# A change to a kernel

A Trainium2 kernel in Tile for eight cores. Each change is traced through the code before it is run; then its result is given, and at the end why.

## The inputs

From the reference program:

~~~python
D_MODEL = 1024
BATCH = 1
SEQ = 256
DEPTH = 2
GRID_W = 64
CTX_LEN = 256
N_MOD = 9
D_FF = 2816
NA_HEADS = 8
NA_HEAD_DIM = 64
NA_WIDTH = NA_HEADS * NA_HEAD_DIM
NA_KH = 8
NA_KW = 16
POOL_WINDOWS = (2, 4, 8, 16)
POOL_GROUPS = len(POOL_WINDOWS)
POOL_WIDTH = D_MODEL - NA_WIDTH
POOL_GROUP_DIM = POOL_WIDTH // POOL_GROUPS
EVEN_IN_WIDTH = 3 * NA_WIDTH + POOL_WIDTH
EVEN_MIX_WIDTH = NA_WIDTH + POOL_WIDTH
CONV_WIDTH = D_MODEL
CONV_K = 3
N_EVEN = (DEPTH + 1) // 2
N_ODD = DEPTH // 2
RMS_EPS = 1e-6
NEG_INF = -1e30
kernel_name = "hybrid_natten_pool_shortconv_dit"
_drawn_inputs = setup_float32
def setup_float32(seed: int = 0) -> dict:
    key = jax.random.key(0)
    ks = jax.random.split(key, 18)
    D = D_MODEL
    def nrm(k, shape, s):
        return jax.random.normal(k, shape, jnp.float32) * s
    return {
        "x": nrm(ks[0], (BATCH, SEQ, D), 1.0),
        "c": nrm(ks[1], (BATCH, D), 1.0),
        "ctx": nrm(ks[2], (BATCH, CTX_LEN, D), 1.0),
        "c_ctx": nrm(ks[3], (D,), 1.0),
        "mod_w": nrm(ks[4], (DEPTH, D, N_MOD * D), 0.5 * D ** -0.5),
        "mod_b": nrm(ks[5], (DEPTH, N_MOD * D), 0.01),
        "norm_g": 1.0 + nrm(ks[6], (DEPTH, 3, D), 0.02),
        "ffn_w13": nrm(ks[7], (DEPTH, 2, D, 2 * D_FF), D ** -0.5),
        "ffn_w2": nrm(ks[8], (DEPTH, 2, D_FF, D), D_FF ** -0.5),
        "even_w_in": nrm(ks[9], (N_EVEN, D, EVEN_IN_WIDTH), D ** -0.5),
        "even_w_out": nrm(ks[10], (N_EVEN, EVEN_MIX_WIDTH, D), EVEN_MIX_WIDTH ** -0.5),
        "na_rpb": nrm(ks[11], (N_EVEN, NA_HEADS, 2 * NA_KH - 1, 2 * NA_KW - 1), 0.1),
        "pool_w": nrm(ks[12], (N_EVEN, POOL_GROUPS, POOL_GROUP_DIM, POOL_GROUP_DIM), POOL_GROUP_DIM ** -0.5),
        "pool_scale": 1.0 + nrm(ks[13], (N_EVEN, POOL_WIDTH), 0.1),
        "conv_w_in": nrm(ks[14], (N_ODD, D, 3 * CONV_WIDTH), D ** -0.5),
        "conv_w": nrm(ks[15], (N_ODD, CONV_K, CONV_WIDTH), CONV_K ** -0.5),
        "conv_w_out": nrm(ks[16], (N_ODD, CONV_WIDTH, D), CONV_WIDTH ** -0.5),
        "final_g": 1.0 + nrm(ks[17], (D,), 0.02),
    }
def setup_float32(seed=0):
    import zlib
    import numpy as np
    out = dict(_drawn_inputs(seed))
    spreads = {}
    factors = {'mod_b': 3.06, 'norm_g': 3.816, 'na_rpb': 8.0, 'final_g': 2.892}
    for name, (base, spread) in spreads.items():
        noise = np.random.default_rng([zlib.crc32(name.encode()), seed]).standard_normal(out[name].shape)
        drawn = base * np.exp(spread * noise) if base else spread * noise
        out[name] = jnp.asarray(drawn.astype(out[name].dtype))
    for name, factor in factors.items():
        out[name] = (out[name] * factor).astype(out[name].dtype)
    return out
def setup_inputs():
    return {k: jnp.asarray(v).astype(jnp.bfloat16) for k, v in setup_float32(0).items()}
~~~

## The kernel

This version passes the check below.

~~~python
import numpy as np
import ml_dtypes
from concourse import bass, mybir
BF = mybir.dt.bfloat16
F32 = mybir.dt.float32
FP = mybir.dt.float16
I32 = mybir.dt.int32
ACT = mybir.ActivationFunctionType
ALU = mybir.AluOpType
AX = mybir.AxisListType
ALL = ("core_a", "core_b", "hbm")
EPS = 1e-6
NEG = -1e30
HID = 352
MW = [128, 128, 96]
def input_shard_spec():
    return {
        "ffn_w2": (None, None, ALL, None),
        "na_rpb": (None, ALL, None, None),
        "pool_w": (None, ("core_a", "core_b"), "hbm", None),
        "pool_scale": (None, ("core_a", "core_b")),
        "conv_w": (None, None, ALL),
        "conv_w_out": (None, ALL, None),
    }
def _consts():
    ident = np.eye(128, dtype=np.float32)
    anti = ident[::-1]
    sel = np.zeros((128, 16), np.float32)
    sel[np.arange(128), np.arange(128) % 16] = 1.0
    c = np.arange(64)
    start = np.clip(c - 8, 0, 48)
    ok = (c[None, :] >= start[:, None]) & (c[None, :] < start[:, None] + 16)
    m = np.where(ok, 0.0, NEG).astype(np.float32)
    mask = np.zeros((128, 4, 64), np.float32)
    for p in range(128):
        mask[p] = m[63 - (p % 64)][None]
    a = np.zeros((4, 256, 256), np.float32)
    t = np.arange(256)
    for g, w in enumerate((2, 4, 8, 16)):
        lo = np.clip(t - w // 2, 0, 256)
        hi = np.clip(t - w // 2 + w, 0, 256)
        for i in range(256):
            a[g, lo[i]:hi[i], i] = 1.0 / (hi[i] - lo[i])
            a[g, i, i] -= 1.0
    base = np.concatenate([ident, anti, sel, mask.reshape(128, 256)], axis=1)
    return base.astype(ml_dtypes.bfloat16), a.astype(ml_dtypes.bfloat16)
def kernel(tc, ins, outs):
    nc = tc.nc
    out = outs[0]
    V, S, G, T, Q = nc.vector, nc.scalar, nc.gpsimd, nc.tensor, nc.sync
    pid = Q.partition_id()
    base_np, pool_np = _consts()
    base_c = nc.inline_tensor(base_np, name="base_const")
    pool_c = nc.inline_tensor(pool_np, name="pool_const")
    scr = nc.dram_tensor("rpb_scratch", [7, 128], BF)
    with (
        tc.sbuf_pool(name="wp", bufs=1) as wp,
        tc.sbuf_pool(name="mwp", bufs=2) as mwp,
        tc.sbuf_pool(name="cm", bufs=1) as cm,
        tc.sbuf_pool(name="wk", bufs=2) as wk,
        tc.psum_pool(name="ps", bufs=1) as pp,
    ):
        rcv = [cm.tile([128, 1024], BF, name=f"rcv{i}") for i in range(8)]
        hnb = [cm.tile([128, 8, 8, 16], FP, name=f"hn{i}") for i in range(10)]
        mdr = [cm.tile([128, 24, 2], F32, name=f"mdr{i}") for i in range(6)]
        fin = [cm.tile([128, 1024], BF, name=f"fin{i}") for i in range(2)]
        shared = [t[:] for t in rcv + hnb + mdr + fin]
        groups = [list(range(8))]
        with tc.collective(replica_groups=groups, shared_outs=shared, sems=38) as cc:
            nsem = [0]
            def bcast(dst, src, **kw):
                sem = cc.sems[nsem[0]]
                nsem[0] += 1
                inc = cc.remote_dma_broadcast_einops(dst, src, remote_sem=sem, **kw)
                cc.wait_inc(sem, inc, acquire=[dst])
            def psum(tag, shape, dt=F32):
                return pp.tile(shape, dt, name="ps_" + tag, tag=tag)
            rowsA = wk.tile([16, 128], BF, name="rowsA", bufs=1)
            Q.dma_start(out=rowsA[0:8, :], in_=ins["c"][0].rearrange("(k p) -> k p", p=128))
            S.dma_start(out=rowsA[8:16, :], in_=ins["c_ctx"][:].rearrange("(k p) -> k p", p=128))
            base = cm.tile([128, 528], BF, name="base")
            G.dma_start(out=base[:], in_=base_c[:])
            ident, anti, sel, maskc = base[:, 0:128], base[:, 128:256], base[:, 256:272], base[:, 272:528]
            identh = cm.tile([128, 128], FP, name="identh")
            V.tensor_copy(identh[:], ident)
            mwt = {}
            def load_mw(l, g, after=None):
                t = mwp.tile([128, 8, 384], BF, name="mw", tag="mw")
                v = ins["mod_w"][l].rearrange("(k p) n -> p k n", p=128)
                Q.dma_start(out=t[:], in_=v[:, :, bass.ds(pid * 384 + 3072 * g, 384)])
                mwt[l, g] = t
            load_mw(0, 0)
            xin = wk.tile([64, 1024], BF, name="xin", bufs=1)
            for c4 in range(4):
                src = ins["x"] if c4 < 2 else ins["ctx"]
                Q.dma_start(out=xin[16 * c4:16 * c4 + 16, :],
                            in_=src[0, bass.ds(pid * 16 + 128 * (c4 % 2), 16), :])
            rowsB = wk.tile([128, 128], BF, name="rowsB", bufs=1)
            S.dma_start(out=rowsB[0:72, :], in_=ins["mod_b"][0].rearrange("(k p) -> k p", p=128))
            S.dma_start(out=rowsB[72:120, :], in_=ins["norm_g"].rearrange("l g (k p) -> (l g k) p", p=128))
            S.dma_start(out=rowsB[120:128, :], in_=ins["final_g"][:].rearrange("(k p) -> k p", p=128))
            rowsC = wk.tile([76, 128], BF, name="rowsC", bufs=1)
            S.dma_start(out=rowsC[0:72, :], in_=ins["mod_b"][1].rearrange("(k p) -> k p", p=128))
            S.dma_start(out=rowsC[72:75, :], in_=ins["conv_w"][0])
            S.dma_start(out=rowsC[75:76, :], in_=ins["pool_scale"][:, :])
            w13t, w2t = {}, {}
            def load_ffn(l, i):
                t = wp.tile([128, 8, 2 * HID], BF, name=f"w13_{l}{i}")
                v = ins["ffn_w13"][l, i].rearrange("(k p) n -> p k n", p=128)
                Q.dma_start(out=t[:, :, 0:HID], in_=v[:, :, bass.ds(pid * HID, HID)])
                Q.dma_start(out=t[:, :, HID:2 * HID], in_=v[:, :, bass.ds(pid * HID + 2816, HID)])
                u = wp.tile([128, 3, 1024], BF, name=f"w2_{l}{i}")
                w = ins["ffn_w2"][l, i]
                Q.dma_start(out=u[:, 0:2, :], in_=w[0:256].rearrange("(j p) n -> p j n", p=128))
                Q.dma_start(out=u[0:96, 2, :], in_=w[256:352])
                w13t[l, i], w2t[l, i] = t, u
            ones = cm.tile([128, 128], BF, name="ones")
            V.memset(ones[:], 1.0 / 1024.0)
            pA = psum("m", [128, 16], BF)
            T.transpose(pA[:], rowsA[:], ident[0:16, 0:16])
            scf = cm.tile([128, 8, 2], F32, name="scf")
            S.activation(scf[:].rearrange("p k s -> p s k"), pA[:].rearrange("p (s k) -> p s k", s=2), ACT.Silu)
            sc = cm.tile([128, 8, 2, 2], BF, name="sc")
            V.tensor_copy(sc[:, :, 0, :], scf[:])
            V.tensor_tensor(sc[:, :, 1, :], scf[:], sc[:, :, 0, :], ALU.subtract)
            pB = psum("m", [128, 128], BF)
            T.transpose(pB[:], rowsB[:], ident)
            colB = cm.tile([128, 128], F32, name="colB")
            V.tensor_copy(colB[:], pB[:])
            pC = psum("m", [128, 76], BF)
            T.transpose(pC[:], rowsC[:], ident[0:76, 0:76])
            colC = cm.tile([128, 76], F32, name="colC")
            V.tensor_copy(colC[:], pC[:])
            gcol = lambda l, i: colB[:, 72 + (l * 3 + i) * 8:72 + (l * 3 + i) * 8 + 8]
            fg = colB[:, 120:128]
            md = {}
            def mods(l, g):
                t = mwt[l, g]
                pm = psum("m", [128, 3, 2, 2])
                for j in range(3):
                    for k in range(8):
                        T.matmul(pm[:, j], lhsT=t[:, k, j * 128:(j + 1) * 128], rhs=sc[:, k],
                                 start=k == 0, stop=k == 7)
                pay = wk.tile([128, 3, 2], F32, name="mpay", tag="mpay")
                V.tensor_copy(pay[:], pm[:, :, 0, :])
                V.tensor_tensor(pay[:], pay[:], pm[:, :, 1, :], ALU.add)
                i = l * 3 + g
                bcast(mdr[i][:], pay[:], repeat="R p j s -> S p (R j) s")
                m = cm.tile([128, 24, 2], F32, name=f"md{i}")
                bsrc = (colB if l == 0 else colC)[:, 24 * g:24 * g + 24]
                V.tensor_tensor(m[:], mdr[i][:], bsrc.unsqueeze(2).to_broadcast([128, 24, 2]), ALU.add)
                n = 2 if (l == 0 and g < 2) else 1
                gs = cm.tile([128, 2, 8], F32, name=f"gs{i}")
                for s in range(n):
                    V.scalar_tensor_tensor(gs[:, s, :], m[:, 8:16, s], 1.0, gcol(l, g), ALU.add, ALU.mult)
                gt = cm.tile([128, 2, 8], F32, name=f"gt{i}")
                for s in range(n):
                    V.tensor_scalar(gt[:, s, :], m[:, 16:24, s], 1.0 if g == 1 else 0.5, None, ALU.mult)
                md[l, g] = (gs, m, gt)
            def bk(ap):
                return ap.unsqueeze(2).to_broadcast([128, 8, 16])
            def rstd(stat, n):
                v = wk.tile([128, n], F32, name="nv", tag=f"nv{n}")
                V.tensor_scalar(v[:], stat, EPS, None, ALU.add)
                y = wk.tile([128, n], F32, name="ny", tag=f"ny{n}")
                V.tensor_scalar(y[:].bitcast(I32), v[:].bitcast(I32), -0.5, 1597463007.0, ALU.mult, ALU.add)
                for _ in range(2):
                    a = wk.tile([128, n], F32, name="na", tag=f"na{n}")
                    V.tensor_tensor(a[:], y[:], y[:], ALU.mult)
                    b = wk.tile([128, n], F32, name="nb", tag=f"nb{n}")
                    V.scalar_tensor_tensor(b[:], a[:], -0.5, v[:], ALU.mult, ALU.mult)
                    y2 = wk.tile([128, n], F32, name="ny", tag=f"ny{n}")
                    V.scalar_tensor_tensor(y2[:], b[:], 1.5, y[:], ALU.add, ALU.mult)
                    y = y2
                return y
            nh = [0]
            def send_hn(z):
                i = nh[0] % 10
                nh[0] += 1
                bcast(hnb[i][:], z, repeat="R p k t -> S p R k t")
                return hnb[i]
            def norm_send(xn, s, lg):
                sq = wk.tile([128, 8, 16], BF, name="sq", tag="sq")
                S.activation(sq[:], xn, ACT.Square)
                st = psum("st", [128, 16])
                for k in range(8):
                    T.matmul(st[:], lhsT=ones[:], rhs=sq[:, k, :], start=k == 0, stop=k == 7)
                gs, m, _ = md[lg]
                xg = wk.tile([128, 8, 16], F32, name="xg", tag="xg")
                V.tensor_tensor(xg[:], xn, bk(gs[:, s, :]), ALU.mult)
                r = rstd(st[:], 16)
                xr = wk.tile([128, 8, 16], F32, name="xr", tag="xr")
                V.tensor_tensor(xr[:], xg[:], r[:].unsqueeze(1).to_broadcast([128, 8, 16]), ALU.mult)
                z = wk.tile([128, 8, 16], FP, name="z", tag="z", bufs=4)
                V.tensor_tensor(z[:], xr[:], bk(m[:, 0:8, s]), ALU.add)
                return send_hn(z[:])
            nr = [0]
            def a2a(ysb):
                i = nr[0] % 8
                nr[0] += 1
                bcast(rcv[i][:], ysb, rearrange="R (S t) d -> S (R t) d")
                return rcv[i]
            def residual(x_old, r, gate, name):
                ps = psum("s", [128, 8, 16])
                for k in range(8):
                    T.matmul(ps[:, k, :], lhsT=r[:, k * 128:(k + 1) * 128], rhs=sel, start=True, stop=True)
                t1 = wk.tile([128, 8, 16], F32, name="t1", tag="t1")
                V.tensor_tensor(t1[:], ps[:], bk(gate), ALU.mult)
                xn = cm.tile([128, 8, 16], F32, name=name)
                V.tensor_tensor(xn[:], t1[:], x_old, ALU.add)
                return xn
            def evict_y(y0, y1):
                ysb = wk.tile([128, 1024], BF, name="ysb", tag="ysb", bufs=3)
                S.copy(ysb[:, 0:512], y0[:])
                V.tensor_copy(ysb[:, 512:1024], y1[:])
                return a2a(ysb[:])
            def ffn(hn, l, i):
                w13, w2 = w13t[l, i], w2t[l, i]
                hs = []
                for m in range(3):
                    mp = MW[m]
                    ps = psum(f"ab{m}", [128, 2, 128])
                    for ab in range(2):
                        for k in range(8):
                            T.matmul(ps[0:mp, ab, :], lhsT=w13[:, k, ab * HID + m * 128:ab * HID + m * 128 + mp],
                                     rhs=hn[:, :, k, :], start=k == 0, stop=k == 7)
                    sa = wk.tile([128, 128], F32, name="sa", tag=f"sa{m}")
                    S.activation(sa[0:mp, :], ps[0:mp, 0, :], ACT.Silu)
                    h = wk.tile([128, 128], BF, name="h", tag=f"h{m}")
                    V.tensor_tensor(h[0:mp, :], sa[0:mp, :], ps[0:mp, 1, :], ALU.mult)
                    hs.append(h)
                ys = []
                for n in range(2):
                    y = psum(f"y{n}", [128, 512])
                    for m in range(3):
                        mp = MW[m]
                        T.matmul(y[:], lhsT=hs[m][0:mp, :], rhs=w2[0:mp, m, n * 512:(n + 1) * 512],
                                 start=m == 0, stop=m == 2)
                    ys.append(y)
                return evict_y(*ys)
            mods(0, 0)
            load_ffn(0, 0)
            pX = psum("y0", [128, 8, 64], BF)
            for k in range(8):
                T.transpose(pX[:, k, :], xin[:, k * 128:(k + 1) * 128], ident[0:64, 0:64])
            xr4 = cm.tile([128, 4, 8, 16], F32, name="xr4")
            V.tensor_copy(xr4[:].rearrange("p c k t -> p k c t"), pX[:].rearrange("p k (c t) -> p k c t", c=4))
            sq4 = wk.tile([128, 4, 8, 16], BF, name="sq4", bufs=1)
            S.activation(sq4[:], xr4[:], ACT.Square)
            st4 = psum("st", [128, 64])
            for k in range(8):
                T.matmul(st4[:], lhsT=ones[:], rhs=sq4[:, :, k, :], start=k == 0, stop=k == 7)
            r4 = rstd(st4[:], 64)
            xn4 = wk.tile([128, 4, 8, 16], F32, name="xn4", bufs=1)
            V.tensor_tensor(xn4[:], xr4[:],
                            r4[:].rearrange("p (c t) -> p c t", c=4).unsqueeze(2).to_broadcast([128, 4, 8, 16]),
                            ALU.mult)
            hn0 = [None] * 4
            gs, m, _ = md[0, 0]
            for c4 in (2, 3, 0, 1):
                s = c4 // 2
                xg = wk.tile([128, 8, 16], F32, name="xg", tag="xg")
                V.tensor_tensor(xg[:], xn4[:, c4], bk(gs[:, s, :]), ALU.mult)
                z = wk.tile([128, 8, 16], FP, name="z", tag="z", bufs=4)
                V.tensor_tensor(z[:], xg[:], bk(m[:, 0:8, s]), ALU.add)
                hn0[c4] = send_hn(z[:])
            xres = [xr4[:, c4] for c4 in range(4)]
            load_mw(0, 1)
            ev = ins["even_w_in"][0].rearrange("(k p) n -> p k n", p=128)
            wqu = wp.tile([128, 8, 128], BF, name="wqu")
            wkv = wp.tile([128, 8, 128], BF, name="wkv")
            Q.dma_start(out=wkv[:, :, 0:64], in_=ev[:, :, bass.ds(pid * 64 + 512, 64)])
            Q.dma_start(out=wkv[:, :, 64:128], in_=ev[:, :, bass.ds(pid * 64 + 1024, 64)])
            Q.dma_start(out=wqu[:, :, 0:64], in_=ev[:, :, bass.ds(pid * 64, 64)])
            Q.dma_start(out=wqu[:, :, 64:128], in_=ev[:, :, bass.ds(pid * 64 + 1536, 64)])
            wcomb = wp.tile([128, 1024], BF, name="wcomb")
            Q.dma_start(out=wcomb[0:64, :], in_=ins["even_w_out"][0, bass.ds(pid * 64, 64), :])
            wop = wp.tile([128, 1024], BF, name="wop")
            pq = Q.snap(pid // 2)
            Q.dma_start(out=wop[:], in_=ins["even_w_out"][0, bass.ds(pq * 128 + 512, 128), :])
            pmat = wp.tile([128, 2, 256], BF, name="pmat")
            Q.dma_start(out=pmat[:], in_=pool_c[bass.ds(pq, 1), :, :].rearrange("o (j p) n -> p (o j) n", p=128))
            pw = wp.tile([64, 128], BF, name="pw")
            Q.dma_start(out=pw[:], in_=ins["pool_w"][0, 0])
            rrow = wk.tile([7, 128], BF, name="rrow", bufs=1)
            V.memset(rrow[:], 0.0)
            Q.dma_start(out=rrow[:, 48:79], in_=ins["na_rpb"][0, 0, 4:11, :])
            Q.dma_start(out=scr[:, :], in_=rrow[:])
            braw = wk.tile([128, 2, 4, 64], BF, name="braw", bufs=1)
            for i in range(2):
                for r2 in range(2):
                    Q.dma_start(out=braw[64 * r2:64 * r2 + 64, i],
                                in_=bass.AP(scr, (2 - 2 * i + r2) * 128, [[1, 64], [128, 4], [1, 64]]))
            bias = cm.tile([128, 2, 256], BF, name="bias")
            for i in range(2):
                V.tensor_tensor(bias[:, i, :], braw[:, i].rearrange("p a b -> p (a b)"), maskc, ALU.add)
            got = [None] * 4
            hn1 = [None] * 4
            order = (2, 3, 0, 1)
            for c4 in order:
                got[c4] = ffn(hn0[c4], 0, 0)
                if c4 == 2:
                    mods(0, 1)
                    pP = psum("m", [128, 64], BF)
                    T.transpose(pP[:], pw[:], ident[0:64, 0:64])
                    pwT = wk.tile([128, 64], BF, name="pwT", bufs=1)
                    V.tensor_scalar(pwT[:], pP[:], colC[:, 75:76], None, ALU.mult)
                    for n in range(2):
                        pW = psum("m", [128, 512])
                        T.matmul(pW[64:128, :], lhsT=pwT[:], rhs=wop[:, n * 512:(n + 1) * 512], start=True, stop=True)
                        S.copy(wcomb[64:128, n * 512:(n + 1) * 512], pW[64:128, :])
                s = c4 // 2
                xn = residual(xres[c4], got[c4], md[0, 0][2][:, s, :], f"x1_{c4}")
                xres[c4] = xn[:]
                hn1[c4] = norm_send(xn[:], s, (0, 1))
            load_mw(0, 2)
            load_ffn(0, 1)
            kvc = cm.tile([128, 2, 128], FP, name="kvc")
            pkc = psum("ab2", [128, 2, 128])
            for c in range(2):
                for k in range(8):
                    T.matmul(pkc[:, c, :], lhsT=wkv[:, k, :], rhs=hn1[2 + c][:, :, k, :], start=k == 0, stop=k == 7)
            S.copy(kvc[:], pkc[:])
            kv = cm.tile([128, 2, 128], FP, name="kv")
            qu = cm.tile([128, 2, 128], FP, name="qu")
            pk = psum("ab0", [128, 2, 128])
            pqu = psum("ab1", [128, 2, 128])
            for c in range(2):
                for k in range(8):
                    T.matmul(pk[:, c, :], lhsT=wkv[:, k, :], rhs=hn1[c][:, :, k, :], start=k == 0, stop=k == 7)
                for k in range(8):
                    T.matmul(pqu[:, c, :], lhsT=wqu[:, k, :], rhs=hn1[c][:, :, k, :], start=k == 0, stop=k == 7)
            S.copy(kv[:], pk[:])
            V.tensor_scalar(qu[0:64], pqu[0:64], 0.125, None, ALU.mult)
            V.tensor_copy(qu[64:128], pqu[64:128])
            pv = psum("m", [128, 4, 128], FP)
            for j in range(4):
                T.transpose(pv[:, j, :], (kv if j < 2 else kvc)[:, j % 2, :], identh[:])
            vt = cm.tile([128, 4, 64], FP, name="vt")
            V.tensor_copy(vt[:], pv[:, :, 64:128])
            pu = psum("st", [128, 2, 128], FP)
            for j in range(2):
                T.transpose(pu[:, j, :], qu[:, j, :], identh[:])
            ut = cm.tile([128, 2, 64], FP, name="ut")
            V.tensor_copy(ut[:], pu[:, :, 64:128])
            mix = cm.tile([128, 256], BF, name="mix")
            pd = psum("s", [128, 256])
            for j in range(2):
                T.matmul(pd[64:128, :], lhsT=ut[:, j, :], rhs=pmat[:, j, :], start=j == 0, stop=j == 1)
            S.copy(mix[64:128, :], pd[64:128, :])
            rc2 = [None, None]
            for i in range(2):
                sp = psum(f"y{i}", [128, 512])
                T.matmul(sp[:, 0:256], lhsT=qu[0:64, i, :], rhs=kv[0:64].rearrange("p c t -> p (c t)"),
                         start=True, stop=False)
                T.matmul(sp[:, 0:256], lhsT=anti, rhs=bias[:, i, :], start=False, stop=True)
                T.matmul(sp[:, 256:512], lhsT=qu[0:64, i, :], rhs=kvc[0:64].rearrange("p c t -> p (c t)"),
                         start=True, stop=True)
                nm = wk.tile([128, 1], F32, name="nm", tag="nm")
                V.reduce_max(nm[:], sp[:], AX.X, negate=True)
                pe = wk.tile([128, 512], F32, name="pe", tag="pe")
                sm = wk.tile([128, 1], F32, name="sm", tag="sm")
                S.activation(pe[:], sp[:], ACT.Exp, bias=nm[:], scale=1.0, accum_out=sm[:])
                rs = wk.tile([128, 1], F32, name="rs", tag="rs")
                V.reciprocal(rs[:], sm[:])
                pn = wk.tile([128, 512], BF, name="pn", tag="pn")
                V.tensor_scalar(pn[:], pe[:], rs[:], None, ALU.mult)
                pt = psum("m", [128, 4, 128], BF)
                for j in range(4):
                    T.transpose(pt[:, j, :], pn[:, j * 128:(j + 1) * 128], ident)
                pts = wk.tile([128, 4, 128], BF, name="pts", tag="pts")
                V.tensor_copy(pts[:], pt[:])
                po = psum("st", [128, 128])
                for j in range(4):
                    T.matmul(po[0:64, :], lhsT=vt[:, j, :], rhs=pts[:, j, :], start=j == 0, stop=j == 3)
                S.copy(mix[0:64, i * 128:(i + 1) * 128], po[0:64, :])
                ys = []
                for n in range(2):
                    y = psum(f"ab{n}", [128, 512])
                    T.matmul(y[:], lhsT=mix[:, i * 128:(i + 1) * 128], rhs=wcomb[:, n * 512:(n + 1) * 512],
                             start=True, stop=True)
                    ys.append(y)
                rc2[i] = evict_y(*ys)
            mods(0, 2)
            hn2 = [None, None]
            for c in range(2):
                xn = residual(xres[c], rc2[c], md[0, 1][2][:, 0, :], f"x2_{c}")
                xres[c] = xn[:]
                hn2[c] = norm_send(xn[:], 0, (0, 2))
            load_mw(1, 0)
            load_ffn(1, 0)
            load_mw(1, 1)
            wcv = wp.tile([128, 8, 3, 128], BF, name="wcv")
            cv = ins["conv_w_in"][0].rearrange("(k p) n -> p k n", p=128)
            for j in range(3):
                Q.dma_start(out=wcv[:, :, j, :], in_=cv[:, :, bass.ds(pid * 128 + 1024 * j, 128)])
            wco = wp.tile([128, 1024], BF, name="wco")
            Q.dma_start(out=wco[:], in_=ins["conv_w_out"][0])
            load_mw(1, 2)
            load_ffn(1, 1)
            def ffn_stage(hn, l, i, gate_lg, next_lg, tag):
                nxt = [None, None]
                for c in range(2):
                    r = ffn(hn[c], l, i)
                    xn = residual(xres[c], r, md[gate_lg][2][:, 0, :], f"{tag}_{c}")
                    xres[c] = xn[:]
                    if next_lg is not None:
                        nxt[c] = norm_send(xn[:], 0, next_lg)
                return nxt
            mods(1, 0)
            hn3 = ffn_stage(hn2, 0, 1, (0, 2), (1, 0), "x3")
            mods(1, 1)
            hn4 = ffn_stage(hn3, 1, 0, (1, 0), (1, 1), "x4")
            mods(1, 2)
            zp = cm.tile([128, 258], F32, name="zp")
            V.memset(zp[:, 0:1], 0.0)
            V.memset(zp[:, 257:258], 0.0)
            pj = [psum(f"ab{j}", [128, 2, 128]) for j in range(3)]
            cgs = cm.tile([128, 2, 128], F32, name="cgs")
            for c in range(2):
                for j in (1, 2, 0):
                    for k in range(8):
                        T.matmul(pj[j][:, c, :], lhsT=wcv[:, k, j, :], rhs=hn4[c][:, :, k, :],
                                 start=k == 0, stop=k == 7)
                S.copy(cgs[:, c], pj[1][:, c])
                V.tensor_tensor(zp[:, 1 + 128 * c:129 + 128 * c], cgs[:, c], pj[2][:, c], ALU.mult)
            hn5 = [None, None]
            rc5 = [None, None]
            for c in range(2):
                a = wk.tile([128, 128], F32, name="ca", tag="ca")
                V.tensor_scalar(a[:], zp[:, 128 * c:128 * c + 128], colC[:, 72:73], None, ALU.mult)
                b = wk.tile([128, 128], F32, name="cb", tag="cb")
                V.scalar_tensor_tensor(b[:], zp[:, 128 * c + 1:128 * c + 129], colC[:, 73:74], a[:], ALU.mult, ALU.add)
                d = wk.tile([128, 128], F32, name="cd", tag="cd")
                V.scalar_tensor_tensor(d[:], zp[:, 128 * c + 2:128 * c + 130], colC[:, 74:75], b[:], ALU.mult, ALU.add)
                e = wk.tile([128, 128], BF, name="ce", tag="ce")
                V.tensor_tensor(e[:], d[:], pj[0][:, c], ALU.mult)
                ys = []
                for n in range(2):
                    y = psum(f"y{n}", [128, 512])
                    T.matmul(y[:], lhsT=e[:], rhs=wco[:, n * 512:(n + 1) * 512], start=True, stop=True)
                    ys.append(y)
                rc5[c] = evict_y(*ys)
            for c in range(2):
                xn = residual(xres[c], rc5[c], md[1, 1][2][:, 0, :], f"x5_{c}")
                xres[c] = xn[:]
                hn5[c] = norm_send(xn[:], 0, (1, 2))
            for c in range(2):
                r = ffn(hn5[c], 1, 1)
                xn = residual(xres[c], r, md[1, 2][2][:, 0, :], f"x6_{c}")
                sq = wk.tile([128, 8, 16], BF, name="sq", tag="sq")
                S.activation(sq[:], xn[:], ACT.Square)
                st = psum("st", [128, 16])
                for k in range(8):
                    T.matmul(st[:], lhsT=ones[:], rhs=sq[:, k, :], start=k == 0, stop=k == 7)
                xg = wk.tile([128, 8, 16], F32, name="xg", tag="xg")
                V.tensor_tensor(xg[:], xn[:], bk(fg), ALU.mult)
                rr = rstd(st[:], 16)
                z = wk.tile([128, 8, 16], BF, name="zo", tag="zo")
                V.tensor_tensor(z[:], xg[:], rr[:].unsqueeze(1).to_broadcast([128, 8, 16]), ALU.mult)
                pf = psum("m", [16, 8, 128], BF)
                for k in range(8):
                    T.transpose(pf[:, k, :], z[:, k, :], ident)
                pay = wk.tile([16, 1024], BF, name="fpay", tag="fpay")
                V.tensor_copy(pay[:], pf[:].rearrange("t k p -> t (k p)"))
                bcast(fin[c][:], pay[:], repeat="R t d -> S (R t) d")
                Q.dma_start(out=out[0, 128 * c:128 * c + 128, :], in_=fin[c][:])
~~~

## The check

Each version is built for the chip and then run in the instruction-level simulator with its race detector on. The run must end, and the outputs must be finite and agree with the reference within bounds. A version can fail by a data race, a semaphore race, a deadlock, NaN or inf, wrong values, a read of memory that it has not written, or a refusal by the build. The simulator fills memory that was never written with NaN and refuses most reads of bytes that still belong to an earlier tile. Tile gives a tile its slot at its first write; tiles of one tag take their slots in the order in which the code first writes them, while other ready work may be reordered; a deadlock over slots is found when the kernel is built. The race detector takes semaphore waits and drains, with what follows from them, as order. Queue order serves between TensorE's matmuls and transposes, except in the row-tile case below; on another engine it does not order a compute instruction's write after an earlier compute instruction's read, whatever the distance. It also counts as data races, when nothing orders them, two engines on one PSUM bank and 32-partition quadrant, reads included; two matmuls from different row tiles of one tiling mode into one bank and quadrant; and two Pool instructions in which different Q7 cores both read or both write the same 16 partitions, the cores being counted from each operand's start partition. A wait on an engine's compute instruction covers its earlier compute instructions. Most reads of SBUF or PSUM bytes last written under another tensor's name are refused, padding included.

## Change 1, to the kernel above

~~~diff
--- before.py
+++ after.py
@@ -83,12 +83,21 @@
             ident, anti, sel, maskc = base[:, 0:128], base[:, 128:256], base[:, 256:272], base[:, 272:528]
             identh = cm.tile([128, 128], FP, name="identh")
             V.tensor_copy(identh[:], ident)
+            pend = []
+            def gate(inst, n=1):
+                for _ in range(n):
+                    if pend:
+                        for d in pend.pop(0)():
+                            tc.add_manual_dep(
+                                d.ins, inst.ins.name,
+                                mybir.DependencyInfo(mybir.DependencyClass.Sync, mybir.DependencyReason.DATA),
+                                reason="load window")
             mwt = {}
             def load_mw(l, g, after=None):
                 t = mwp.tile([128, 8, 384], BF, name="mw", tag="mw")
                 v = ins["mod_w"][l].rearrange("(k p) n -> p k n", p=128)
-                Q.dma_start(out=t[:], in_=v[:, :, bass.ds(pid * 384 + 3072 * g, 384)])
                 mwt[l, g] = t
+                return [Q.dma_start(out=t[:], in_=v[:, :, bass.ds(pid * 384 + 3072 * g, 384)])]
             load_mw(0, 0)
             xin = wk.tile([64, 1024], BF, name="xin", bufs=1)
             for c4 in range(4):
@@ -107,13 +116,15 @@
             def load_ffn(l, i):
                 t = wp.tile([128, 8, 2 * HID], BF, name=f"w13_{l}{i}")
                 v = ins["ffn_w13"][l, i].rearrange("(k p) n -> p k n", p=128)
-                Q.dma_start(out=t[:, :, 0:HID], in_=v[:, :, bass.ds(pid * HID, HID)])
-                Q.dma_start(out=t[:, :, HID:2 * HID], in_=v[:, :, bass.ds(pid * HID + 2816, HID)])
                 u = wp.tile([128, 3, 1024], BF, name=f"w2_{l}{i}")
                 w = ins["ffn_w2"][l, i]
-                Q.dma_start(out=u[:, 0:2, :], in_=w[0:256].rearrange("(j p) n -> p j n", p=128))
-                Q.dma_start(out=u[0:96, 2, :], in_=w[256:352])
                 w13t[l, i], w2t[l, i] = t, u
+                return [
+                    lambda: [Q.dma_start(out=t[:, :, 0:HID], in_=v[:, :, bass.ds(pid * HID, HID)])],
+                    lambda: [Q.dma_start(out=t[:, :, HID:2 * HID], in_=v[:, :, bass.ds(pid * HID + 2816, HID)])],
+                    lambda: [Q.dma_start(out=u[:, 0:2, :], in_=w[0:256].rearrange("(j p) n -> p j n", p=128)),
+                             Q.dma_start(out=u[0:96, 2, :], in_=w[256:352])],
+                ]
             ones = cm.tile([128, 128], BF, name="ones")
             V.memset(ones[:], 1.0 / 1024.0)
             pA = psum("m", [128, 16], BF)
@@ -134,7 +145,7 @@
             gcol = lambda l, i: colB[:, 72 + (l * 3 + i) * 8:72 + (l * 3 + i) * 8 + 8]
             fg = colB[:, 120:128]
             md = {}
-            def mods(l, g):
+            def mods(l, g, ngate=0):
                 t = mwt[l, g]
                 pm = psum("m", [128, 3, 2, 2])
                 for j in range(3):
@@ -143,7 +154,8 @@
                                  start=k == 0, stop=k == 7)
                 pay = wk.tile([128, 3, 2], F32, name="mpay", tag="mpay")
                 V.tensor_copy(pay[:], pm[:, :, 0, :])
-                V.tensor_tensor(pay[:], pay[:], pm[:, :, 1, :], ALU.add)
+                pay_i = V.tensor_tensor(pay[:], pay[:], pm[:, :, 1, :], ALU.add)
+                gate(pay_i, ngate)
                 i = l * 3 + g
                 bcast(mdr[i][:], pay[:], repeat="R p j s -> S p (R j) s")
                 m = cm.tile([128, 24, 2], F32, name=f"md{i}")
@@ -179,7 +191,7 @@
                 nh[0] += 1
                 bcast(hnb[i][:], z, repeat="R p k t -> S p R k t")
                 return hnb[i]
-            def norm_send(xn, s, lg):
+            def norm_send(xn, s, lg, ng=0):
                 sq = wk.tile([128, 8, 16], BF, name="sq", tag="sq")
                 S.activation(sq[:], xn, ACT.Square)
                 st = psum("st", [128, 16])
@@ -192,7 +204,8 @@
                 xr = wk.tile([128, 8, 16], F32, name="xr", tag="xr")
                 V.tensor_tensor(xr[:], xg[:], r[:].unsqueeze(1).to_broadcast([128, 8, 16]), ALU.mult)
                 z = wk.tile([128, 8, 16], FP, name="z", tag="z", bufs=4)
-                V.tensor_tensor(z[:], xr[:], bk(m[:, 0:8, s]), ALU.add)
+                zi = V.tensor_tensor(z[:], xr[:], bk(m[:, 0:8, s]), ALU.add)
+                gate(zi, ng)
                 return send_hn(z[:])
             nr = [0]
             def a2a(ysb):
@@ -209,12 +222,13 @@
                 xn = cm.tile([128, 8, 16], F32, name=name)
                 V.tensor_tensor(xn[:], t1[:], x_old, ALU.add)
                 return xn
-            def evict_y(y0, y1):
+            def evict_y(y0, y1, n=1):
                 ysb = wk.tile([128, 1024], BF, name="ysb", tag="ysb", bufs=3)
                 S.copy(ysb[:, 0:512], y0[:])
-                V.tensor_copy(ysb[:, 512:1024], y1[:])
+                e = V.tensor_copy(ysb[:, 512:1024], y1[:])
+                gate(e, n)
                 return a2a(ysb[:])
-            def ffn(hn, l, i):
+            def ffn(hn, l, i, early=0):
                 w13, w2 = w13t[l, i], w2t[l, i]
                 hs = []
                 for m in range(3):
@@ -225,7 +239,9 @@
                             T.matmul(ps[0:mp, ab, :], lhsT=w13[:, k, ab * HID + m * 128:ab * HID + m * 128 + mp],
                                      rhs=hn[:, :, k, :], start=k == 0, stop=k == 7)
                     sa = wk.tile([128, 128], F32, name="sa", tag=f"sa{m}")
-                    S.activation(sa[0:mp, :], ps[0:mp, 0, :], ACT.Silu)
+                    si = S.activation(sa[0:mp, :], ps[0:mp, 0, :], ACT.Silu)
+                    if m == 0:
+                        gate(si, early)
                     h = wk.tile([128, 128], BF, name="h", tag=f"h{m}")
                     V.tensor_tensor(h[0:mp, :], sa[0:mp, :], ps[0:mp, 1, :], ALU.mult)
                     hs.append(h)
@@ -238,8 +254,9 @@
                                  start=m == 0, stop=m == 2)
                     ys.append(y)
                 return evict_y(*ys)
-            mods(0, 0)
-            load_ffn(0, 0)
+            pend += load_ffn(0, 0)
+            pend.pop(0)()
+            mods(0, 0, 1)
             pX = psum("y0", [128, 8, 64], BF)
             for k in range(8):
                 T.transpose(pX[:, k, :], xin[:, k * 128:(k + 1) * 128], ident[0:64, 0:64])
@@ -262,45 +279,64 @@
                 xg = wk.tile([128, 8, 16], F32, name="xg", tag="xg")
                 V.tensor_tensor(xg[:], xn4[:, c4], bk(gs[:, s, :]), ALU.mult)
                 z = wk.tile([128, 8, 16], FP, name="z", tag="z", bufs=4)
-                V.tensor_tensor(z[:], xg[:], bk(m[:, 0:8, s]), ALU.add)
+                zi = V.tensor_tensor(z[:], xg[:], bk(m[:, 0:8, s]), ALU.add)
+                if c4 == 2:
+                    gate(zi)
                 hn0[c4] = send_hn(z[:])
             xres = [xr4[:, c4] for c4 in range(4)]
-            load_mw(0, 1)
             ev = ins["even_w_in"][0].rearrange("(k p) n -> p k n", p=128)
             wqu = wp.tile([128, 8, 128], BF, name="wqu")
             wkv = wp.tile([128, 8, 128], BF, name="wkv")
-            Q.dma_start(out=wkv[:, :, 0:64], in_=ev[:, :, bass.ds(pid * 64 + 512, 64)])
-            Q.dma_start(out=wkv[:, :, 64:128], in_=ev[:, :, bass.ds(pid * 64 + 1024, 64)])
-            Q.dma_start(out=wqu[:, :, 0:64], in_=ev[:, :, bass.ds(pid * 64, 64)])
-            Q.dma_start(out=wqu[:, :, 64:128], in_=ev[:, :, bass.ds(pid * 64 + 1536, 64)])
             wcomb = wp.tile([128, 1024], BF, name="wcomb")
-            Q.dma_start(out=wcomb[0:64, :], in_=ins["even_w_out"][0, bass.ds(pid * 64, 64), :])
             wop = wp.tile([128, 1024], BF, name="wop")
             pq = Q.snap(pid // 2)
-            Q.dma_start(out=wop[:], in_=ins["even_w_out"][0, bass.ds(pq * 128 + 512, 128), :])
             pmat = wp.tile([128, 2, 256], BF, name="pmat")
-            Q.dma_start(out=pmat[:], in_=pool_c[bass.ds(pq, 1), :, :].rearrange("o (j p) n -> p (o j) n", p=128))
             pw = wp.tile([64, 128], BF, name="pw")
-            Q.dma_start(out=pw[:], in_=ins["pool_w"][0, 0])
+            bias = cm.tile([128, 2, 256], BF, name="bias")
+            def load_even():
+                return [
+                    Q.dma_start(out=wkv[:, :, 0:64], in_=ev[:, :, bass.ds(pid * 64 + 512, 64)]),
+                    Q.dma_start(out=wkv[:, :, 64:128], in_=ev[:, :, bass.ds(pid * 64 + 1024, 64)]),
+                    Q.dma_start(out=wqu[:, :, 0:64], in_=ev[:, :, bass.ds(pid * 64, 64)]),
+                    Q.dma_start(out=wqu[:, :, 64:128], in_=ev[:, :, bass.ds(pid * 64 + 1536, 64)]),
+                ]
+            def load_eout():
+                return [
+                    Q.dma_start(out=pw[:], in_=ins["pool_w"][0, 0]),
+                    Q.dma_start(out=wop[:], in_=ins["even_w_out"][0, bass.ds(pq * 128 + 512, 128), :]),
+                    Q.dma_start(out=wcomb[0:64, :], in_=ins["even_w_out"][0, bass.ds(pid * 64, 64), :]),
+                    Q.dma_start(out=pmat[:],
+                                in_=pool_c[bass.ds(pq, 1), :, :].rearrange("o (j p) n -> p (o j) n", p=128)),
+                ]
             rrow = wk.tile([7, 128], BF, name="rrow", bufs=1)
             V.memset(rrow[:], 0.0)
-            Q.dma_start(out=rrow[:, 48:79], in_=ins["na_rpb"][0, 0, 4:11, :])
-            Q.dma_start(out=scr[:, :], in_=rrow[:])
+            S.dma_start(out=rrow[:, 48:79], in_=ins["na_rpb"][0, 0, 4:11, :])
+            S.dma_start(out=scr[:, :], in_=rrow[:])
             braw = wk.tile([128, 2, 4, 64], BF, name="braw", bufs=1)
             for i in range(2):
                 for r2 in range(2):
-                    Q.dma_start(out=braw[64 * r2:64 * r2 + 64, i],
+                    S.dma_start(out=braw[64 * r2:64 * r2 + 64, i],
                                 in_=bass.AP(scr, (2 - 2 * i + r2) * 128, [[1, 64], [128, 4], [1, 64]]))
-            bias = cm.tile([128, 2, 256], BF, name="bias")
             for i in range(2):
                 V.tensor_tensor(bias[:, i, :], braw[:, i].rearrange("p a b -> p (a b)"), maskc, ALU.add)
+            wcv = wp.tile([128, 8, 3, 128], BF, name="wcv")
+            cv = ins["conv_w_in"][0].rearrange("(k p) n -> p k n", p=128)
+            wco = wp.tile([128, 1024], BF, name="wco")
+            def load_cv(j):
+                return [Q.dma_start(out=wcv[:, :, j, :], in_=cv[:, :, bass.ds(pid * 128 + 1024 * j, 128)])]
+            pend += [lambda: load_mw(0, 1), load_even, load_eout, lambda: load_mw(0, 2)]
+            pend += load_ffn(0, 1) + [lambda: load_mw(1, 0)] + load_ffn(1, 0) + [lambda: load_mw(1, 1)]
+            pend += [lambda: load_cv(1), lambda: load_cv(2), lambda: load_cv(0), lambda: load_mw(1, 2),
+                     lambda: [Q.dma_start(out=wco[:], in_=ins["conv_w_out"][0])]]
+            pend += load_ffn(1, 1)
             got = [None] * 4
             hn1 = [None] * 4
             order = (2, 3, 0, 1)
             for c4 in order:
-                got[c4] = ffn(hn0[c4], 0, 0)
+                got[c4] = ffn(hn0[c4], 0, 0, 1 if c4 == 2 else 0)
                 if c4 == 2:
                     mods(0, 1)
+                if c4 == 3:
                     pP = psum("m", [128, 64], BF)
                     T.transpose(pP[:], pw[:], ident[0:64, 0:64])
                     pwT = wk.tile([128, 64], BF, name="pwT", bufs=1)
@@ -312,9 +348,7 @@
                 s = c4 // 2
                 xn = residual(xres[c4], got[c4], md[0, 0][2][:, s, :], f"x1_{c4}")
                 xres[c4] = xn[:]
-                hn1[c4] = norm_send(xn[:], s, (0, 1))
-            load_mw(0, 2)
-            load_ffn(0, 1)
+                hn1[c4] = norm_send(xn[:], s, (0, 1), int(c4 == 1))
             kvc = cm.tile([128, 2, 128], FP, name="kvc")
             pkc = psum("ab2", [128, 2, 128])
             for c in range(2):
@@ -330,7 +364,8 @@
                     T.matmul(pk[:, c, :], lhsT=wkv[:, k, :], rhs=hn1[c][:, :, k, :], start=k == 0, stop=k == 7)
                 for k in range(8):
                     T.matmul(pqu[:, c, :], lhsT=wqu[:, k, :], rhs=hn1[c][:, :, k, :], start=k == 0, stop=k == 7)
-            S.copy(kv[:], pk[:])
+            ki = S.copy(kv[:], pk[:])
+            gate(ki, 1)
             V.tensor_scalar(qu[0:64], pqu[0:64], 0.125, None, ALU.mult)
             V.tensor_copy(qu[64:128], pqu[64:128])
             pv = psum("m", [128, 4, 128], FP)
@@ -386,32 +421,20 @@
             for c in range(2):
                 xn = residual(xres[c], rc2[c], md[0, 1][2][:, 0, :], f"x2_{c}")
                 xres[c] = xn[:]
-                hn2[c] = norm_send(xn[:], 0, (0, 2))
-            load_mw(1, 0)
-            load_ffn(1, 0)
-            load_mw(1, 1)
-            wcv = wp.tile([128, 8, 3, 128], BF, name="wcv")
-            cv = ins["conv_w_in"][0].rearrange("(k p) n -> p k n", p=128)
-            for j in range(3):
-                Q.dma_start(out=wcv[:, :, j, :], in_=cv[:, :, bass.ds(pid * 128 + 1024 * j, 128)])
-            wco = wp.tile([128, 1024], BF, name="wco")
-            Q.dma_start(out=wco[:], in_=ins["conv_w_out"][0])
-            load_mw(1, 2)
-            load_ffn(1, 1)
-            def ffn_stage(hn, l, i, gate_lg, next_lg, tag):
+                hn2[c] = norm_send(xn[:], 0, (0, 2), c)
+            def ffn_stage(hn, l, i, gate_lg, next_lg, tag, early):
                 nxt = [None, None]
                 for c in range(2):
-                    r = ffn(hn[c], l, i)
+                    r = ffn(hn[c], l, i, early if c == 0 else 0)
+                    if c == 0:
+                        mods(*next_lg)
                     xn = residual(xres[c], r, md[gate_lg][2][:, 0, :], f"{tag}_{c}")
                     xres[c] = xn[:]
                     if next_lg is not None:
-                        nxt[c] = norm_send(xn[:], 0, next_lg)
+                        nxt[c] = norm_send(xn[:], 0, next_lg, c)
                 return nxt
-            mods(1, 0)
-            hn3 = ffn_stage(hn2, 0, 1, (0, 2), (1, 0), "x3")
-            mods(1, 1)
-            hn4 = ffn_stage(hn3, 1, 0, (1, 0), (1, 1), "x4")
-            mods(1, 2)
+            hn3 = ffn_stage(hn2, 0, 1, (0, 2), (1, 0), "x3", 0)
+            hn4 = ffn_stage(hn3, 1, 0, (1, 0), (1, 1), "x4", 1)
             zp = cm.tile([128, 258], F32, name="zp")
             V.memset(zp[:, 0:1], 0.0)
             V.memset(zp[:, 257:258], 0.0)
@@ -422,7 +445,8 @@
                     for k in range(8):
                         T.matmul(pj[j][:, c, :], lhsT=wcv[:, k, j, :], rhs=hn4[c][:, :, k, :],
                                  start=k == 0, stop=k == 7)
-                S.copy(cgs[:, c], pj[1][:, c])
+                ci = S.copy(cgs[:, c], pj[1][:, c])
+                gate(ci, 1 - c)
                 V.tensor_tensor(zp[:, 1 + 128 * c:129 + 128 * c], cgs[:, c], pj[2][:, c], ALU.mult)
             hn5 = [None, None]
             rc5 = [None, None]
@@ -441,6 +465,7 @@
                     T.matmul(y[:], lhsT=e[:], rhs=wco[:, n * 512:(n + 1) * 512], start=True, stop=True)
                     ys.append(y)
                 rc5[c] = evict_y(*ys)
+            mods(1, 2)
             for c in range(2):
                 xn = residual(xres[c], rc5[c], md[1, 1][2][:, 0, :], f"x5_{c}")
                 xres[c] = xn[:]
~~~

### Trace

1. The hunks, in order.
 - `pend` and `gate(inst, n)`: pops closures and adds a manual edge per DMA.
 - `load_mw`: returns its DMA in a list; tag `mw`, two slots.
 - `load_ffn`: returns three closures over `t`, `u`, `v`, `w`.
 - `mods`, `norm_send`, `evict_y`, `ffn`: keep an instruction handle and call `gate`.
 - Start: `load_ffn(0, 0)` goes through `pend`, its first closure run at once.
 - First norm: `gate(zi)` at c4 == 2.
 - `load_even`, `load_eout`, `load_cv`: closures; `wcv`, `wco`, `bias` tiles declared earlier; `rrow`, `scr`, `braw` DMAs move from Q to S.
 - First FFN loop: `early`; the `pw` block moves to c4 == 3.
 - Attention: `gate(ki, 1)`; the old load blocks are removed.
 - `ffn_stage`: `mods(*next_lg)` inside, after the first `ffn`.
 - Conv: `gate(ci, 1 - c)`; `mods(1, 2)` moves after the conv loop.

2. Which way does the edge point? The call is `tc.add_manual_dep(d.ins, inst.ins.name, ...)`, the DMA first and the compute instruction's name second. The sibling facility that queues instructions behind a given one adds an edge to it from each of the later instructions, so "from" is the dependent. The DMA therefore waits for an instruction already traced. Every new edge points backward in code order.

3. Is every load traced before its reader? A missed one would leave NaN bytes, or a KeyError in `mwt`. Before the FFN loop: `pend` holds F00a, F00b, F00c. `pend.pop(0)()` issues F00a. `mods(0, 0, 1)` issues F00b. `gate(zi)` at c4 == 2, the first trip, issues F00c. `pend` is empty, then receives 20 entries: MW01, EVEN, EOUT, MW02, F01a-c, MW10, F10a-c, MW11, CV1, CV2, CV0, MW12, WCO, F11a-c.

4. The FFN loop, order 2, 3, 0, 1.
 - c4 = 2: `gate(si, early)` with 1 gives MW01, `evict_y` gives EVEN. `mods(0, 1)` then finds `mwt[0, 1]`.
 - c4 = 3: `evict_y` gives EOUT. The block under `if c4 == 3` then reads `pw` and `wop`, both written by EOUT. This is why that block had to move from c4 = 2.
 - c4 = 0: `evict_y` gives MW02.
 - c4 = 1: `evict_y` gives F01a; `norm_send(..., int(c4 == 1))` gives F01b.
 The kv and qu matmuls read `wkv`, `wqu` (EVEN). The pool matmul reads `pmat` (EOUT), and the output matmul reads `wcomb`, rows 0:64 from EOUT and 64:128 from `S.copy`.

5. Attention onward. `gate(ki, 1)` gives F01c. The two `evict_y` give MW10 and F10a. `mods(0, 2)` has MW02. `norm_send(..., c)` gives nothing at c = 0 and F10b at c = 1.
 Stage x3: `ffn(hn2[0], 0, 1)` reads F01a-c, all issued; its eviction gives F10c; `mods(1, 0)` has MW10; at c = 1 the eviction gives MW11 and the norm gives CV1.
 Stage x4: `ffn(hn3[0], 1, 0)` reads F10a-c; `early` = 1 gives CV2, the eviction CV0; `mods(1, 1)` has MW11; at c = 1 MW12, then WCO.
 Conv: all three `wcv` slices are issued; `gate(ci, 1 - c)` gives F11a at c = 0. `wco` is issued. The two evictions give F11b and F11c. `mods(1, 2)` has MW12, and the last FFN reads F11a-c. That makes 20 pops; later gates meet an empty list, guarded by `if pend`. No reader precedes its writer.

6. Do closures capture the wrong variable? `t`, `u`, `v`, `w` are locals of each `load_ffn` call. `ev`, `cv`, `pq`, `wcv`, `wco` are not rebound later. `gate` is shadowed only by the parameter of `residual`, where `bk(gate)` wants the parameter. `pend +=` stands in `kernel`'s own scope. All 20 entries return lists, as the loop in `gate` expects.

7. Can slots of tag `mw` deadlock? Two slots; first writes run 00, 01, 02, 10, 11, 12. The third, MW02, waits for `mods(0, 0)`; MW10 for `mods(0, 1)`; MW11 for `mods(0, 2)`; MW12 for `mods(1, 0)`. In each case that `mods` is traced before the load: MW12 comes in stage x4, `mods(1, 0)` in stage x3. Tag `m` in PSUM has one slot, and each `pm` is read by two V instructions before the next `m` tile. The moved `mods` calls keep that succession.

8. Can a gated DMA on Q block something its gate needs? EOUT waits for the c4 = 3 V copy, which needs matmuls over F00a-c, all issued earlier; the `pw` transpose on TensorE comes after those matmuls. F00c waits for `zi`, which needs `mods(0, 0)`, whose weights come from the ungated `load_mw(0, 0)`. All the new edges go backward, so they close no cycle with the traced order. The eight cores run one program and keep the same order of collectives.

9. Do the collectives still count right? Six `mods`, 16 hidden sends (4 + 4 + 2 + 2 + 2 + 2), 14 `a2a` (4 + 2 + 2 + 2 + 2 + 2), two `fin`: 38, equal to `sems=38`. Each use has its own semaphore, so no other use's increments can meet its wait.

10. Can a remote write reach `hnb` or `rcv` before the old reader finishes? Index order is unchanged, since `mods` uses only the single-use `mdr[i]`. `hnb[0]` is rewritten by the x3 send. That send needs every core's `ffn(hn2[0], 0, 1)` payload, which needs hn2, attention and kvc, hence every core's use of hn0[2]. `rcv[0]` is rewritten at the first eviction of stage x4, after every core's hn3, which descends from its x1_2. The order follows from data. `hnb[4]`, read by kvc, is rewritten for hn5, also downstream.

11. Are modulation values ready? hn1 needs `md[0, 1]`, made at c4 = 2 before the first `norm_send`. In `ffn_stage`, `mods(*next_lg)` comes before the c = 0 `norm_send(..., next_lg)`. x5 needs `md[1, 1]`, hn5 needs `md[1, 2]`; both exist by then. `next_lg` is never None in the two calls.

12. The move to the S queue: does `scr` remain ordered? The chain is memset of `rrow`, DMA into `rrow[:, 48:79]`, DMA to `scr`, four DMAs out of `scr`. The Trainium skill's DMA page warns that two DMAs of one queue are not ordered and that the completion semaphore must be waited on. The writer and readers still name the same handle `scr`, so the generated RAW wait follows the access and not the issuing engine. The moved DMAs use no `pid`, so no Q register is read on S. They neither cast nor transpose, which the same skill page allows on ACT.

13. Legality and space: `Sync` edges from a DMA to a V or S instruction become semaphore waits. Tiles, shapes and tags are unchanged, so SBUF and the eight PSUM banks are as before. The new enum value and the `.ins` fields cannot be verified from the printed lines.

14. Weighing: no fault was met. The riskiest new access is the `pw` and `wop` read in the c4 = 3 trip. It is closed by the third pop, `evict_y` of that same `ffn`, which issues EOUT just before. What remains is the builder's handling of manual edges and the `scr` chain on S. The forecast is a pass.

Verdict before the run: it passes the check (chance of passing: 87 in 100).

### Result

The version passed the check.

## Why change 1 passed

A near version produced NaN or inf:

~~~text
concourse.bass_interp.WorkerFailure: Worker process crashed during simulation: 1 (exit code 1), 2 (exit code 1), 3 (exit code 1), 4 (exit code 1), 5 (exit code 1), 6 (exit code 1), 7 (exit code 1), 8 (exit code 1)
Worker 1 raised bass_rust.NonfiniteError: ps_m_433 has 8192 nan elements, 100%
(The other workers' errors are in this exception's `raised`, and on stderr.)
~~~

From that version to this one:

~~~diff
--- before.py
+++ after.py
@@ -337,4 +337,5 @@
                 if c4 == 2:
                     mods(0, 1)
+                if c4 == 3:
                     pP = psum("m", [128, 64], BF)
                     T.transpose(pP[:], pw[:], ident[0:64, 0:64])
~~~

The riskiest spot is the block that reads `pw` and `wop`. Before the change, both loads were issued ahead of the FFN loop. Now `load_eout` is the third entry of the refilled `pend`, and a gate has to pop it before the block is traced.

At c4 = 2, `gate(si, early)` pops `load_mw(0, 1)` and the eviction pops `load_even`. `load_eout` comes out only at the c4 = 3 eviction. `if c4 == 3:` puts the block just after that `ffn` call, so `pw` has a writer before `T.transpose(pP[:], pw[:], ident[0:64, 0:64])`.

The near version lacks that line, so the block runs in the c4 = 2 trip. The transpose then has no earlier write to wait for. `ps_m_433 has 8192 nan elements, 100%` fits: `pP` is [128, 64], or 8192 elements, and no other tile of tag `m` has that size. All eight workers crashed, as one program order would give.

The rule comes from the code and the stated check: a read waits only for writes that the program placed before it, and unwritten memory holds NaN. The other 19 entries also precede their readers.

On a chip. No chip run of this version is shown, and a pass in the simulator leaves that open.

The trace in hindsight. Step 4 decided it: EOUT is popped by the c4 = 3 `evict_y`, just before the block that reads `pw` and `wop`, and it says why the block "had to move from c4 = 2". The near run confirms that. Recounted: 4 + 8 + 5 + 3 = 20 entries, and 6 + 16 + 14 + 2 = 38 sends. Step 2 inferred the edge direction from a sibling facility, and step 12 assumed that accesses through `scr` are tracked across the move to S. Step 13 left the enum value and `.ins` fields open. The pass settles that the build accepts them and that the simulator finds no fault in the `scr` chain; it does not by itself prove the edge direction.

To carry over. When loads become closures popped from a queue by later instructions, count the pops up to each reader and check that the load's write is issued before that reader is traced.
